# A change to a kernel

A Trainium2 kernel in raw Bass. Each change is traced through the code before it is run; then its result is given, and at the end why.

## The inputs

From the reference program:

~~~python
D_MODEL = 1024
BATCH = 1
SEQ = 256
DEPTH = 2
HEAD_DIM = 64
N_SB_HEADS = 12
SB_WIDTH = N_SB_HEADS * HEAD_DIM
N_MEM_HEADS = 4
MEM_WIDTH = N_MEM_HEADS * HEAD_DIM
MEM_TOKENS = 256
MIX_WIDTH = SB_WIDTH + MEM_WIDTH
POOL_WINDOWS = (2, 4, 8, 16)
N_POOL_GROUPS = len(POOL_WINDOWS)
POOL_WIDTH = SB_WIDTH
POOL_GROUP = POOL_WIDTH // N_POOL_GROUPS
D_FF = -(-8 * D_MODEL // (3 * 256)) * 256
SB_BLOCK = 128
N_A_LAYERS = DEPTH // 2
N_B_LAYERS = DEPTH - N_A_LAYERS
EPS = 1e-6
DEPTH_2 = 1
N_HEADS_A = 8
N_IDX_HEADS = 8
IDX_DIM = 32
TOPK_TOKENS = 256
N_HEADS_B = 8
N_KV_GROUPS_B = 2
HEADS_PER_GROUP = N_HEADS_B // N_KV_GROUPS_B
CMP_BLOCK = 32
CMP_STRIDE = 16
CMP_HIDDEN = 128
SLC_BLOCK = 64
N_SLC_BLOCKS = 16
WINDOW = 512
FORCED_SCORE = 1.0e4
N_BUCKETS = 32
MAX_DISTANCE = 128
D_FF_2 = 4 * D_MODEL
Q_BLOCK_A = 128
Q_BLOCK_B = 64
W_QA = N_HEADS_A * HEAD_DIM
W_KA = HEAD_DIM
W_VA = HEAD_DIM
W_QI = N_IDX_HEADS * IDX_DIM
W_KI = IDX_DIM
W_WI = N_IDX_HEADS
def setup_inputs(seed=0):
    out = dict(first_inputs(seed))
    for name, value in second_inputs(seed + 1).items():
        if name != "x":
            out[name + "_2"] = value
    return out
def setup_inputs(seed=0):
    import zlib
    import numpy as np
    out = dict(_drawn_inputs(seed))
    spreads = {}
    factors = {'mem_norm': 8.0,
     'kv_norm': 2.841,
     'b_norm_mix': 4.897,
     'norm_mix_2': 3.283,
     'cmp_pe_k_2': 8.0,
     'cmp_pe_v_2': 3.078,
     'norm_mlp_2': 3.141,
     'norm_final_2': 2.727}
    for name, (base, spread) in spreads.items():
        noise = np.random.default_rng([zlib.crc32(name.encode()), seed]).standard_normal(out[name].shape)
        drawn = base * np.exp(spread * noise) if base else spread * noise
        out[name] = __import__('jax').numpy.asarray(drawn.astype(out[name].dtype))
    for name, factor in factors.items():
        out[name] = (out[name] * factor).astype(out[name].dtype)
    return out
~~~

## The kernel

This version passes the check below. Parts that the changes do not touch are left out, as marked.

~~~python
from contextlib import ExitStack
import numpy as np
import concourse.bass as bass
from concourse import mybir
S = 256
D = 1024
P = 128
KC = D // P
FF1 = 2816
FF2 = 4096
SB = 768
HD = 64
UNIT = 2048
NRAW = 4
# ... lines 15 to 19 left out
C_QA, C_KA, C_VA, C_QI, C_KI, C_WI, C_QB, C_KVB, C_GB = 0, 512, 576, 640, 896, 928, 936, 1448, 2216
C_KC, C_VC, C_KS, C_VS, C_KW, C_VW = (C_KVB + 128 * n for n in range(6))
# ... lines 22 to 26 left out
U0, G0, EMPTIED_BY, PAIR = {}, {}, [], []
_u = 0
for _n, _c, _g, _e in JOBS:
    U0[_n], G0[_n] = _u, len(EMPTIED_BY)
# ... lines 31 to 40 left out
NORMS = ["a_mix", "mem", "a_ffn", "b_mix", "b_ffn", "final1", "mix2", "mlp2", "final2"]
NORM = {n: i for i, n in enumerate(NORMS)}
SET = {n: i for i, n in enumerate(["a_mix", "mem", "a_ffn", "b_mix", "b_ffn", "mix2", "branches", "mlp2"])}
# ... lines 44 to 46 left out
def build(nc, A):
# ... lines 48 to 50 left out
    with ctx:
        def sem(name):
            return ctx.enter_context(nc.semaphore(name))
# ... lines 54 to 60 left out
        w_lo = place("w_lo", NRAW * UNIT, f32r)
        raw = place("raw", NRAW * UNIT, at=0)
        w_hi = place("w_hi", NRAW * UNIT, f32r)
        x_sb = place("x_sb", 2 * D)
# ... lines 65 to 76 left out
        xn = place("xn", 2 * D)
# ... lines 78 to 88 left out
        gates = place("gates", 2 * 2 * D, at=r2)
        mlp_a = place("mlp_a", 2 * 1024, at=r2)
        mlp_b = place("mlp_b", 2 * 1024, at=work_b)
        gfin = place("gfin", D, at=work_b)
# ... lines 93 to 99 left out
        projA = over("projA", 2 * D)
        memx = over("memx", 2 * D)
# ... lines 102 to 113 left out
        qB = over("qB", 2 * D)
# ... lines 115 to 120 left out
        sb_neg_r = place("sb_neg_r", 384, f32r, at=cur["at"])
        cur["at"] += 384
        memPB = over("memPB", 4 * 512)
        cur["at"] = r1
        strip = over("strip", 16 * 384)
        front = over("front", 2 * W_FRONT)
        TT = over("TT", 16 * S)
        prob = over("prob", 3 * 384)
# ... lines 129 to 134 stand in the diff
                                                                  "pool_loaded", "out_stored"))
        s_tabp, s_tab, s_tabd, s_strip = sem("table_product"), sem("table_copied"), sem("table_stored"), sem("strips_loaded")
        s_gamT, s_gam = sem("gamma_transposed"), sem("gamma_copied")
        s_ssq, s_rst, s_half, s_sig = sem("squares_summed"), sem("rms_inverted"), sem("half_multiplied"), sem("gates_ready")
        s_tp, s_nhi, s_nlo = sem("normed_transposed"), sem("normed_hi"), sem("normed_lo")
        s_dve, s_act = sem("dve_chain"), sem("act_chain")
        s_gfin, s_tin, s_sbc = sem("final_gamma_loaded"), sem("table_inputs_loaded"), sem("sb_consts_loaded")
        s_pool, s_poolc, s_grp = sem("pooled"), sem("pooled_copied"), sem("grouped")
        s_ghi, s_glo = sem("grouped_hi"), sem("grouped_lo")
        s_qk, s_qkc = sem("qk_transposed"), sem("qk_copied")
        s_lg, s_m, s_e, s_p = sem("logits"), sem("row_max"), sem("exps"), sem("probs")
        s_pt, s_ptc, s_pv = sem("probs_transposed"), sem("probsT_copied"), sem("values_mixed")
        s_ohi, s_olo = sem("pair_hi"), sem("pair_lo")
        s_z, s_abs, s_sbe, s_sbl, s_tri, s_wt, s_sbpv = (sem(n) for n in ("sb_scores", "sb_negated", "sb_log1p",
            "sb_softplus", "sb_summed", "sb_weights", "sb_mixed"))
        s_neg, s_qkd, s_ptd = sem("sb_mask_rounded"), sem("qk_copied_dve"), sem("probsT_copied_dve")
        s_sg, s_hb, s_ht, s_hhi, s_hlo = (sem(n) for n in ("gate_act", "hidden", "hidden_transposed",
                                                         "hidden_hi", "hidden_lo"))
        s_x2p, s_x2h, s_x2, s_gel, s_cmpp, s_cmpc = (sem(n) for n in ("cmp_tokens", "cmp_hi", "cmp_lo",
            "cmp_gelu", "cmp_kv", "cmp_kv_copied"))
        s_uarg, s_tanh = sem("gelu_arg"), sem("gelu_tanh")
        s_clg, s_clm, s_cex, s_cp, s_cpt, s_cptc = (sem(n) for n in ("cmp_logits", "cmp_shifted", "cmp_exps",
            "cmp_probs", "cmp_probsT", "cmp_probsT_copied"))
        s_gb, s_ix, s_rl, s_ac = (sem(n) for n in ("head_gates", "index_products", "index_relu",
                                                       "index_summed"))
        s_mx = sem("branches_mixed")
        s_sel = sem("selection_ready")
        s_idr = sem("identity_rounded")
        s_fin = sem("final_rows")
        s_ind = sem("cmp_inputs_loaded")
        s_gm = sem("gated_product")
        s_peT, s_pec, s_x2t = sem("embeddings_transposed"), sem("embeddings_copied"), sem("cmp_tokens_transposed")
        def tok(t, cols, T):
            return t[:, T * cols:(T + 1) * cols]
# ... lines 169 to 176 left out
        def ring(t, u):
            return t[:, (u % NRAW) * UNIT:(u % NRAW + 1) * UNIT]
# ... lines 179 to 202 left out
        def mem_probsT(h, lo=0, hi=512):
            return (pb, pt)[h // 2][:, 512 * (h % 2) + lo:512 * (h % 2) + hi]
        def sb_half(t, p, e, lo=0, hi=384):
            return t[:, 768 * (p % 2) + 384 * e + lo:768 * (p % 2) + 384 * e + hi]
        block = ctx.enter_context(nc.Block())
        PASSES = ((0, 0), (0, 1), (1, 0))
        @block.sync
# ... lines 210 to 217 stand in the diff
                sp.dma_start(ring(raw, us)[:, 0:n], src).then_inc(s_raw[us % NRAW], 16)
            def job(name, lo=0, hi=None):
                for j in range(lo, hi or dict((n, c) for n, c, _, _ in JOBS)[name]):
                    load(U0[name] + j, 0, A[name][j * P:(j + 1) * P, :])
            def job_loop(name, lo, n):
# ... lines 223 to 229 stand in the diff
            sp.dma_start(poolM[:, :], A["pool"]).then_inc(s_pin, 16)
            sp.dma_start(wgrp[0:96, :].rearrange("p (c n) -> p c n", c=8),
                         A["a_w_group"].rearrange("g (c p) n -> p (g c) n", p=96)).then_inc(s_pin, 16)
            sp.dma_start(relb[0:32, :], A["rel_bias_2"]).then_inc(s_tin, 16)
            sp.dma_start(onehot[0:33, :], A["onehot"]).then_inc(s_tin, 16)
            for name in ("mem_a", "mem_b", "a_out"):
                job(name)
            sp.dma_start(sbc[:, :], A["sb_consts"]).then_inc(s_sbc, 16)
            job("a_gu", 0, 2)
            job_loop("a_gu", 2, 5)
            for name in ("a_down", "kv", "q", "b_out"):
                job(name)
            job("b_gu", 0, 2)
            job_loop("b_gu", 2, 5)
            for name in ("b_down", "front"):
                job(name)
            load(U0["front_rest"], 0, A["front_rest"], 8 * 192)
            for name in ("cmp", "gates", "branch_a", "branch_b", "out2"):
                job(name)
            job_loop("up2", 0, 4)
            job_loop("down2", 0, 4)
            for T in range(2):
                sp.wait_ge(s_fin, T + 2)
                sp.dma_start(A["out"][T * P:(T + 1) * P, :], tok(xn, D, T)).then_inc(s_out, 16)
            sp.wait_ge(s_out, 32)
        @block.gpsimd
        def _(pool):
            pool.wait_ge(s_tab, 1)
            pool.dma_start(A["table"], stage[0:16, 0:512]).then_inc(s_tabd, 16)
            pool.wait_ge(s_mm, U0["b_down"] + 1)
            pool.dma_start(gfin[:, :], A["final_norm"].partition_broadcast(P)).then_inc(s_gfin, 16)
            pool.wait_ge(s_mm, U0["b_down"] + 11)
            pool.wait_ge(s_tabd, 16)
            pool.dma_start(strip[:, :].rearrange("p (h c) -> p h c", h=16),
                           bass.AP(A["table"].tensor, 0, [[1, P], [512, 16], [1, 384]])).then_inc(s_strip, 16)
            pool.dma_start(caus[:, :], A["causal"]).then_inc(s_strip, 16)
            for n, kv in enumerate(("k", "v")):
                pool.dma_start(per[16 * n:16 * n + 16, :], A[f"cmp_pe_{kv}_2"].rearrange("(j r) d -> j (r d)", r=2))\
                    .then_inc(s_ind, 16)
                pool.dma_start(w2[:, HD * n:HD * n + HD], A[f"cmp_w2_{kv}_2"]).then_inc(s_ind, 16)
            pool.wait_ge(s_mm, U0["down2"] + 1)
            pool.dma_start(gfin[:, :], A["norm_final_2"].partition_broadcast(P)).then_inc(s_gfin, 16)
        @block.scalar
        def _(act):
            A_ = nc.scalar.activation
# ... lines 275 to 279 left out
            def split_hi(us, i=0, n=UNIT):
                act.wait_ge(s_raw[us % NRAW], 16 * (us // NRAW + 1) + 16 * i)
                if not (isinstance(i, int) and us + 4 * i < NRAW):
                    act.wait_ge(s_mm, 4 * i + us - NRAW + 1)
                A_(ring(w_hi, us)[:, 0:n], ring(raw, us)[:, 0:n], ACT.Copy).then_inc(s_hi, 1)
            def split_job(name, n):
                for j in range(n):
                    split_hi(U0[name] + j)
            def squares(name, src, nb):
                for T in range(2):
                    ins = A_(tok(xn, D, T)[:, 512 * nb:512 * nb + 512], tok(src, D, T)[:, 512 * nb:512 * nb + 512],
                             ACT.Square, accum_out=ssq[:, 2 * nb + T:2 * nb + T + 1])
                if nb:
                    ins.then_inc(s_ssq, 1)
            def transposed_hi(k, dsts, banks):
                for r in banks:
                    act.wait_ge(s_tp, 4 * k + r + 1)
                    for j in range(2):
                        for g, hi in dsts:
                            c = 2 * r + j
                            src = bank(4 + r, S * j, S * j + S)
                            if g is None:
                                ins = A_(ch(hi, c), src, ACT.Copy)
                            else:
                                ins = A_(ch(hi, c), src, ACT.Copy, scale=gam[:, g + c:g + c + 1])
                    ins.then_inc(s_nhi, 1)
            def enter_norm(norm, prev, set_, dsts, following):
                split_hi(U0[following])
                split_hi(U0[following] + 1)
                transposed_hi(SET[set_], dsts, (0, 1))
                act.wait_ge(s_gdve, emptied(G0[prev], "dve"))
                squares(norm, x_sb, 0)
                transposed_hi(SET[set_], dsts, (2, 3))
                act.wait_ge(s_gdve, emptied(G0[prev] + 1, "dve"))
                squares(norm, x_sb, 1)
            def mem_exps(stage, h):
                act.wait_ge(s_m, A0[stage] + h + 1)
                for T in range(2):
                    ins = A_(mem_probs(stage, h, S * T, S * T + S), bank(MEM_L[h // 2] + h % 2, S * T, S * T + S), ACT.Exp,
                             bias=m_max[h][:, T:T + 1], accum_out=m_sum[h][:, T:T + 1])
                ins.then_inc(s_e, 1)
            def mem_copy(stage, p):
                act.wait_ge(s_pt, A0[stage] + 2 * p + 1)
                A_(mem_probsT(2 * p), bank(MEM_T[p]), ACT.Copy).then_inc(s_ptc, 1)
            def mem_hi(stage, p):
                pair_hi((O0[stage] + p, 6 + p), s_pv, A0[stage] + 2 * p + 2)
            def pair_hi(end, sem_, val):
                o, c = end
                act.wait_ge(sem_, val)
                A_(ch(m_hi, c), bank(OB + o % 2, 0, S), ACT.Copy).then_inc(s_ohi, 1)
            act.wait_ge(s_cst, 32)
            A_(ident_r[:, :], ident[:, :], ACT.Copy).then_inc(s_idr, 1)
            act.wait_ge(s_gamT, 1)
            A_(gam[:, 0:NGROW], bank(0, 0, NGROW), ACT.Copy).then_inc(s_gam, 1)
            act.wait_ge(s_gam, 1)
            def presplit(name):
                for j in range(2):
                    split_hi(U0[name] + j)
            def rest(name, n):
                for j in range(2, n):
                    split_hi(U0[name] + j)
            def empty_group(g, view, norm, func=ACT.Copy, hi=512):
                act.wait_ge(s_rst, NORM["mix2" if norm == "front" else norm] + 1)
                for T in range(2):
                    ins = A_(view[:, T], bank(2 * PAIR[g] + T, 0, hi), func, scale=rst[norm][:, T:T + 1])
                ins.then_inc(s_gact, 1)
            def both(t, cols, lo, n=512):
# ... lines 347 to 356 stand in the diff
            transposed_hi(k_m, to_m, (0,))
            split_hi(U0["in"] + 2)
            transposed_hi(k_m, to_m, (1,))
            split_hi(U0["in"] + 3)
            transposed_hi(k_m, to_m, (2,))
            split_hi(U0["mem_a"])
            transposed_hi(k_m, to_m, (3,))
            def empty_wide(name, dst, units, norm, then):
                act.wait_ge(s_mm, U0[name] + units)
                empty_group(G0[name], both(dst, D, 0), norm)
                split_hi(then)
                empty_group(G0[name] + 1, both(dst, D, 512), norm)
            empty_wide("in", projA, 4, "a_mix", U0["mem_a"] + 1)
# ... lines 370 to 376 left out
            for r in range(4):
                act.wait_ge(s_pool, r + 1)
                A_(poolT[0:96, 512 * r:512 * r + 512], ps[0:96, 4 + r, :], ACT.Copy).then_inc(s_poolc, 1)
# ... lines 380 to 382 left out
            for c in range(6):
                act.wait_ge(s_grp, c + 1)
                g = 8 * len(GAMMAS) + c
                A_(ch(m_hi, c), bank(c % 4, 0, S), ACT.Copy, scale=gam[:, g:g + 1]).then_inc(s_ghi, 1)
            def q_copy(k, dst, b, scale):
                act.wait_ge(s_qk, k + 1)
                A_(dst, bank(b), ACT.Copy, scale=scale).then_inc(s_qkc, 1)
            act.wait_ge(s_tabp, 1)
            A_(stage[0:16, 0:512], ps[0:16, 6, 0:512], ACT.Copy).then_inc(s_tab, 1)
# ... lines 392 to 402 left out
            def gated_act(name, done, norm):
                act.wait_ge(s_rst, NORM[norm] + 1)
                def body(bs, i, last=False, final=False):
                    b_of = bs + 2 * i
                    if not last:
                        for q in range(1 if final else 2):
                            split_hi(U0[name] + 2 * bs + 2 + q, i)
# ... lines 410 to 412 left out
                        for T in range(2):
                            g0 = 1024 * (bs % 2) + 256 * T
                            ins = A_(mlp_a[:, g0:g0 + 256], bank(2 * PAIR[G0[name] + bs] + T, 0, 256), ACT.Sigmoid,
                                     scale=rst[norm][:, T:T + 1])
                        ins.then_inc(s_sg, 1)
                        if final:
                            split_hi(U0[name] + 2 * bs + 3)
                    if last or not isinstance(b_of, int) or b_of >= 1:
                        b = bs - 1
                        act.wait_ge(s_ht, done + b + 1 + 2 * i)
                        A_(h_hi[:, bass.ds(512 * b + 1024 * i, 512)], bank(4 + b % 2), ACT.Copy).then_inc(s_hhi, 1)
# ... lines 424 to 434 left out
            for j in range(2, 10):
                split_hi(U0["a_down"] + j)
            split_hi(U0["a_down"] + 10)
            enter_norm("b_mix", "a_down", "b_mix", [(GCOL["kv_norm"], a_hi), (GCOL["b_norm_mix"], m_hi)], "kv")
            for b in range(3):
                split_hi(U0["kv"] + 2 * b + 2)
                if b < 2:
                    split_hi(U0["kv"] + 2 * b + 3)
                act.wait_ge(s_mm, U0["kv"] + 2 * b + 2)
                empty_group(G0["kv"] + b, both(kvB, 2 * SB, 512 * b), "b_mix")
            split_hi(U0["q"] + 1)
# ... lines 446 to 449 left out
            split_hi(U0["b_out"])
            split_hi(U0["b_out"] + 1)
            act.wait_ge(s_half, HALF["q"] + 1)
            empty_group(G0["q"], both(qB, D, 0), "b_mix")
            act.preload_act_table_set("natural_log_exp_and_others")
            act.wait_ge(s_sbc, 16)
            A_(sb_neg_r[:, :], sb_neg, ACT.Copy).then_inc(s_neg, 1)
            q_copy(6, ch(qTB, 0, 2), 4, HD ** -0.5)
            act.wait_ge(s_mm, U0["q"] + 4)
            empty_group(G0["q"] + 1, both(qB, D, 512), "b_mix")
            def sb_softplus(p):
                powered = []
                for e in range(2):
# ... lines 463 to 465 left out
                    A_(v, v, ACT.Exp).then_inc(s_act, 1)
                    powered.append(chain[0])
                for e in range(2):
                    act.wait_ge(s_act, powered[e])
                    v = sb_half(sbE, p, e)
                    A_(v, v, ACT.Ln, bias=1.0).then_inc(s_sbe, 1)
            def sb_weights(p):
# ... lines 473 to 475 left out
                A_(sbW[:, 768 * (p % 2):768 * (p % 2) + 768].rearrange("p (z n) -> p z n", z=2),
# ... lines 477 to 507 left out
            for b in range(5):
                us = U0["front"] + 2 * b + 2
# ... lines 510 to 517 left out
                act.wait_ge(s_mm, min(us, U0["cmp"]))
# ... lines 519 to 521 left out
            A_(gb.rearrange("p (t n) -> p t n", t=2), both(front, W_FRONT, C_GB, 24), ACT.Sigmoid).then_inc(s_gb, 1)
            act.preload_act_table(ACT.Exp)
            act.wait_ge(s_peT, 1)
            A_(peT, bank(6, 0, 32), ACT.Copy).then_inc(s_pec, 1)
            act.wait_ge(s_x2p, 1)
            A_(x2h, pb[:, 0:960], ACT.Copy).then_inc(s_x2h, 1)
# ... lines 528 to 530 left out
            def index_relu(h):
# ... lines 532 to 534 left out
                A_(pt[:, 512 * (h % 2):512 * (h % 2) + 512], bank(L0 + h % 2), ACT.Relu).then_inc(s_rl, 1)
# ... lines 536 to 538 left out
            A_(gth, ga2, ACT.Tanh).then_inc(s_tanh, 1)
# ... lines 540 to 543 left out
            A_(vcmp, bank(7, 0, 128), ACT.Copy).then_inc(s_cmpc, 1)
# ... lines 545 to 550 left out
            A_(pc_v, pc_v, ACT.Exp).then_inc(s_cex, 1)
            split_hi(U0["gates"] + 2)
            act.wait_ge(s_cpt, 1)
            A_(pct[:, :], bank(7), ACT.Copy).then_inc(s_cptc, 1)
# ... lines 555 to 557 left out
            for i in range(n + 5):
# ... lines 559 to 568 left out
                if 2 <= i < n + 2:
# ... lines 570 to 572 left out
                    A_(pt[:, 512 * (a % 2):512 * (a % 2) + 384], bank(TB + a % 2, 0, 384), ACT.Copy).then_inc(s_ptc, 1)
# ... lines 574 to 578 left out
            for n in range(2):
                v = both(gates, 2 * D, D * n, D)
                A_(v, v, ACT.Sigmoid).then_inc(s_sig, 1)
# ... lines 582 to 589 left out
            def up2(bs, i, last=False, final=False):
                b_of = bs + 2 * i
                if not last:
                    for q in range(1 if final else 2):
                        split_hi(U0["up2"] + 2 * bs + 2 + q, i)
# ... lines 595 to 597 left out
                    for T in range(2):
                        r0 = 1024 * (bs % 2) + 512 * T
                        ins = A_(mlp_a[:, r0:r0 + 512], bank(2 * PAIR[G0["up2"] + bs] + T), ACT.Relu,
                                 scale=rst["mlp2"][:, T:T + 1])
                    ins.then_inc(s_gact, 1)
                    if final:
                        split_hi(U0["up2"] + 2 * bs + 3)
                if last or not isinstance(b_of, int) or b_of >= 1:
                    b = bs - 1
                    act.wait_ge(s_ht, 22 + b + 1 + 2 * i)
                    A_(h_hi[:, bass.ds(1024 * b + 2048 * i, 1024)],
                       ps[:, 4 + 2 * (b % 2):6 + 2 * (b % 2), :].rearrange("p z n -> p (z n)"), ACT.Copy)\
# ... lines 610 to 619 left out
            for nb in range(2):
                act.wait_ge(s_gdve, emptied(G0["down2"] + nb, "dve"))
                squares("final2", x_sb, nb)
        @block.vector
        def _(dve):
# ... lines 625 to 630 left out
            def split_lo(us, i=0, n=UNIT):
                dve.wait_ge(s_hi, us + 1 + 4 * i)
                V.tensor_tensor(ring(w_lo, us)[:, 0:n], ring(raw, us)[:, 0:n],
                                ring(w_hi, us)[:, 0:n].bitcast(fp32), ALU.subtract).then_inc(s_lo, 1)
            def presplit(name):
                for j in range(2):
                    split_lo(U0[name] + j)
            def rest(name, n):
                for j in range(2, n):
                    split_lo(U0[name] + j)
            def inverse_rms(name):
# ... lines 642 to 644 left out
                link(V.tensor_scalar(var, var, 1.0 / D, EPS, ALU.mult, ALU.add))
# ... lines 646 to 654 left out
            def transposed_lo(k, dsts, banks):
                for r in banks:
                    dve.wait_ge(s_nhi, 4 * k + r + 1)
                    for j in range(2):
                        for g, hi, lo in dsts:
                            c = 2 * r + j
                            src, h = bank(4 + r, S * j, S * j + S), ch(hi, c).bitcast(fp32)
                            if g is None:
                                ins = V.tensor_tensor(ch(lo, c), src, h, ALU.subtract)
                            else:
                                ins = V.scalar_tensor_tensor(ch(lo, c), src, gam[:, g + c:g + c + 1], h,
                                                             ALU.mult, ALU.subtract)
                    ins.then_inc(s_nlo, 1)
            def half_done(name, nb, units):
                if nb == 0:
# ... lines 670 to 672 left out
            def add_to_x(name, units, nb):
                half_done(name, nb, units)
                v = x_sb[:, :].rearrange("p (t n) -> p t n", t=2)[:, :, 512 * nb:512 * nb + 512]
                V.tensor_tensor(v, v, pair_banks(PAIR[G0[name] + nb]), ALU.add).then_inc(s_gdve, 1)
            def enter_norm(norm, prev, units, set_, dsts, following):
                split_lo(U0[following])
                split_lo(U0[following] + 1)
# ... lines 680 to 684 left out
            def pair_lo(end):
                o, c = end
                dve.wait_ge(s_ohi, o + 1)
                V.tensor_tensor(ch(m_lo, c), bank(OB + o % 2, 0, S), ch(m_hi, c).bitcast(fp32),
                                ALU.subtract).then_inc(s_olo, 1)
# ... lines 690 to 709 left out
            V.memset(relb[32:33, :], NEG).then_inc(s_dve, 1)
            V.memset(cw[:, 60:80], 0.0).then_inc(s_dve, 1)
            chain[0] += 2
            link(V.memset(pc[:, :], 0.0))
            dve.wait_ge(s_gam, 1)
            g1, g2 = GCOL["norm_mix_2"], GCOL["final_norm"]
            V.tensor_tensor(gam[:, g1:g1 + 8], gam[:, g1:g1 + 8], gam[:, g2:g2 + 8], ALU.mult).then_inc(s_dve, 1)
# ... lines 717 to 726 stand in the diff
            transposed_lo(k_m, to_m, (1,))
            split_lo(U0["in"] + 3)
            transposed_lo(k_m, to_m, (2,))
            split_lo(U0["mem_a"])
            transposed_lo(k_m, to_m, (3,))
            split_lo(U0["mem_a"] + 1)
            inverse_rms("mem").then_inc(s_rst, 1)
            presplit("mem_b")
            presplit("a_out")
            for c in range(6):
                dve.wait_ge(s_ghi, c + 1)
                g = 8 * len(GAMMAS) + c
                V.scalar_tensor_tensor(ch(m_lo, c), bank(c % 4, 0, S), gam[:, g:g + 1], ch(m_hi, c).bitcast(fp32),
                                       ALU.mult, ALU.subtract).then_inc(s_glo, 1)
# ... lines 741 to 753 left out
            def gated_dve(name, done, norm):
                def body(bs, i, last=False, final=False):
                    b_of = bs + 2 * i
                    if not last:
                        for q in range(1 if final else 2):
                            split_lo(U0[name] + 2 * bs + 2 + q, i)
# ... lines 760 to 762 left out
                        def times(dst, lo, sem_):
# ... lines 764 to 767 left out
                            ins.then_inc(sem_, 1)
# ... lines 769 to 773 left out
                        if final:
                            split_lo(U0[name] + 2 * bs + 3)
                    if last or not isinstance(b_of, int) or b_of >= 1:
# ... lines 777 to 779 left out
                        V.tensor_tensor(h_lo[:, cols], bank(4 + b % 2), h_hi[:, cols].bitcast(fp32), ALU.subtract)\
# ... lines 781 to 848 left out
            def final_rows(name, dst, load_no, sem_):
                dve.wait_ge(s_gfin, 16 * load_no)
                for T in range(2):
                    ins = V.scalar_tensor_tensor(tok(dst, D, T), tok(x_sb, D, T), rst[name][:, T:T + 1], gfin[:, :],
# ... lines 853 to 880 left out
            V.tensor_tensor(x2l, pb[:, 0:960], x2h.bitcast(fp32), ALU.subtract).then_inc(s_x2, 1)
# ... lines 882 to 926 left out
            V.tensor_tensor(pc_v, pc_v, per_row(cmx), ALU.subtract).then_inc(s_clm, 1)
# ... lines 928 to 935 left out
            split_lo(U0["gates"] + 2)
            split_lo(U0["gates"] + 3)
# ... lines 938 to 941 left out
            for i in range(n + 5):
# ... lines 943 to 985 left out
                if i in GATE_SPLIT:
                    split_lo(U0["gates"] + GATE_SPLIT[i])
            gv = gates[:, :].rearrange("p (t n) -> p t n", t=2)
            split_lo(U0["branch_b"])
            dve.wait_ge(s_mm, U0["branch_a"] + 2)
            dve.wait_ge(s_sig, 1)
            for nb in range(2):
                v = gv[:, :, 512 * nb:512 * nb + 512]
                V.tensor_tensor(v, v, pair_banks(PAIR[G0["branch_a"] + nb]), ALU.mult).then_inc(s_gdve, 1)
            split_lo(U0["branch_b"] + 1)
            split_lo(U0["out2"])
            dve.wait_ge(s_sig, 2)
            for nb in range(2):
                half_done("branch_b", nb, 2)
                va = gv[:, :, 512 * nb:512 * nb + 512]
                vb = gv[:, :, D + 512 * nb:D + 512 * nb + 512]
                V.tensor_tensor(vb, vb, pair_banks(PAIR[G0["branch_b"] + nb]), ALU.mult).then_inc(s_gdve, 1)
                dve.wait_ge(s_gdve, emptied(G0["branch_b"] + nb, "dve"))
                V.tensor_tensor(va, va, vb, ALU.add).then_inc(s_mx, 1)
                if nb:
                    split_lo(U0["out2"] + 1)
                transposed_lo(SET["branches"], [(None, a_hi, a_lo)], (2 * nb, 2 * nb + 1))
            rest("out2", 4)
            enter_norm("mlp2", "out2", 4, "mlp2", [(GCOL["norm_mlp_2"], a_hi, a_lo)], "up2")
            def up2(bs, i, last=False, final=False):
                b_of = bs + 2 * i
                if not last:
                    for q in range(1 if final else 2):
                        split_lo(U0["up2"] + 2 * bs + 2 + q, i)
# ... lines 1015 to 1020 left out
                    if final:
                        split_lo(U0["up2"] + 2 * bs + 3)
                if last or not isinstance(b_of, int) or b_of >= 1:
# ... lines 1024 to 1026 left out
                    V.tensor_tensor(h_lo[:, cols], ps[:, 4 + 2 * (b % 2):6 + 2 * (b % 2), :].rearrange("p z n -> p (z n)"),
                                    h_hi[:, cols].bitcast(fp32), ALU.subtract).then_inc(s_hlo, 1)
# ... lines 1029 to 1042 left out
        def _(pe):
            MM = nc.tensor.matmul
            def group_free(g):
                before = [h for h in range(g) if PAIR[h] == PAIR[g]]
                if before:
                    e = EMPTIED_BY[before[-1]]
                    pe.wait_ge(s_gact if e == "act" else s_gdve, emptied(before[-1], e))
            def mult_pieces(us, pieces, parts, first, last, before=None, need=None):
                wp = [ring(t, us) for t in (w_hi, w_lo)]
                for n, (c, b, wd, off) in enumerate(pieces):
                    if before and n in before:
                        before[n]()
                    if need:
                        need(c)
                    for pn, (ap_, wp_) in enumerate(PASSES):
                        for T in range(2):
                            ins = MM(ps[:, b + T, 0:wd], chT(parts[ap_], c, T), wp[wp_][:, off:off + wd],
                                     start=(c == first and pn == 0), stop=(c == last and pn == 2))
                return ins
            def block_unit(us, i, q, g, parts, wd=512, nk=4, before=None, need=None):
# ... lines 1063 to 1069 stand in the diff
                    return mult_pieces(U0[name] + j, [(c0 + 2 * j + k, 2 * PAIR[g + nb], 512, D * k + 512 * nb)
                                                      for k in ks], parts, *lim, need=need)
                group_free(g)
                first_j = 0
                if between:
                    pe.wait_ge(s_lo, U0[name] + 1)
                    columns(0, 0)
                    between()
                    group_free(g + 1)
                    columns(0, 1).then_inc(s_mm, 1)
                    first_j = 1
                def right_free(also):
                    def call():
                        group_free(g + 1)
# ... lines 1084 to 1096 stand in the diff
                        columns(j, 0).then_inc(s_half, 1)
                        columns(j, 1, (0,))
                        if tail:
                            tail()
                        columns(j, 1, (1,)).then_inc(s_mm, 1)
                    else:
                        mult_pieces(us, pieces, parts, *lim, before=calls, need=need)\
                            .then_inc(s_mm, 1)
                if last_j < n:
                    pe.wait_ge(s_lo, U0[name] + n - 1)
                    columns(n - 2, 0)
                    columns(n - 2, 1, (0,))
                    pe.wait_ge(s_lo, U0[name] + n)
# ... lines 1110 to 1112 left out
                    if tail:
                        tail()
                    columns(n - 1, 1, (1,)).then_inc(s_mm, 1)
            def block_job(name, n, parts, before=None, need=None):
                for b in range(n):
                    group_free(G0[name] + b)
                    for q in range(2):
                        block_unit(U0[name] + 2 * b + q, 0, q, G0[name] + b, parts,
                                   before=before if b + q == 0 else None, need=need if b == 0 else None)
            def normed(set_):
                seen = set()
                def need(c):
                    if c // 2 not in seen:
                        seen.add(c // 2)
                        pe.wait_ge(s_nlo, 4 * SET[set_] + c // 2 + 1)
                return need
            def flips(src, banks):
                for r in banks:
                    for j in range(2):
                        c = 2 * r + j
                        for T in range(2):
                            ins = nc.tensor.transpose(bank(4 + r, S * j + P * T, S * j + P * T + P),
                                                      src(T)[:, P * c:P * c + P], ident[:, :])
                    ins.then_inc(s_tp, 1)
            def x_flips(prev, nb):
                def call():
                    pe.wait_ge(s_gdve, emptied(G0[prev] + nb, "dve"))
                    flips(lambda T: tok(x_sb, D, T), (2 * nb, 2 * nb + 1))
                return call
# ... lines 1142 to 1149 stand in the diff
                    pe.wait_ge(s_mem, 16)
# ... lines 1151 to 1157 stand in the diff
            for r in range(4):
                for c in (2 * r, 2 * r + 1):
                    o = S * (c % 2)
                    for T in range(2):
                        m0 = 1024 * T + S * (c // 2)
                        ins = MM(ps[0:96, 4 + r, o + P * T:o + S], tok(projA, D, T)[:, 96 * c:96 * c + 96],
                                 poolM[:, m0 + P * T:m0 + S], start=(T == 0), stop=(T == 1))
                ins.then_inc(s_pool, 1)
# ... lines 1166 to 1193 left out
            two_chunks(4, lambda c, T: tok(projA, D, T)[:, SB + P * c:SB + P * c + P])
            two_chunks(5, mem_keys(0))
            def mem_logits(stage, p, qT, mkT):
                for T in range(2):
                    for e in range(2):
                        r = slice(64 * e, 64 * e + 64)
# ... lines 1200 to 1239 left out
            wide_job("a_out", 4, MH, tail=x_flips("a_out", 0))
            def gated_pe(name, done, set_, prev):
                need = normed(set_)
                def mult(bs, i):
# ... lines 1244 to 1249 left out
                    for q in range(2):
                        block_unit(U0[name] + 2 * bs + q, i, q, G0[name] + bs, AH,
                                   before={2: x_flips(prev, 1)} if start and q == 0 else None,
                                   need=need if start else None)
# ... lines 1254 to 1279 left out
            wide_job("a_down", 11, HH, need=hidden(0), between=a_last_flip, tail=x_flips("a_down", 0))
            block_job("kv", 3, AH, before={2: x_flips("a_down", 1)}, need=normed("b_mix"))
            srcs = {"q": lambda c, T: tok(qB, D, T)[:, P * c:P * c + P],
                    "k": lambda c, T: tok(kvB, 2 * SB, T)[:, P * c:P * c + P], "m": mem_keys(1)}
            def b_round(r, after):
                def call():
                    pe.wait_ge(s_gact, after)
                    t, c0 = B_ROUNDS[r]
                    two_chunks(4 + (r if r < 4 else r % 2), lambda c, T: srcs[t](c0 + c, T))
# ... lines 1289 to 1381 left out
            for r in range(8):
# ... lines 1383 to 1389 left out
                if r < 5:
                    c0 = (C_QA, C_QA + 256, C_QB, C_QB + 256, C_QI)[r]
# ... lines 1392 to 1395 left out
                else:
                    c0 = (C_KS, C_KW)[r - 6]
                    flip64(b, 0, c0)
                    flip64(b, S, c0 + HD).then_inc(s_qk, 1)
            pe.wait_ge(s_x2, 1)
            pe.wait_ge(s_qkc, 15)
            for n in range(2):
                us = U0["cmp"] + n
                pe.wait_ge(s_lo, us + 1)
# ... lines 1405 to 1411 left out
            def index_products(h):
# ... lines 1413 to 1415 left out
                for T in range(2):
                    c0 = S * (8 + h // 4) + P * T
                    ins = MM(bank(L0 + h % 2, S * T, S * T + S), TT[r, c0:c0 + P], TT[r, 11 * S:12 * S],
# ... lines 1419 to 1436 left out
            for T in range(2):
                for h in range(8):
                    c0 = 60 * T + 15 * (h // 2)
                    r = slice(64 * (h % 2), 64 * (h % 2) + 64)
                    ins = MM(bank(4 + h % 2, c0, c0 + 15), q_head(4, h, T), kcmpT[r, 15 * (h // 4):15 * (h // 4) + 15],
                             start=True, stop=True)
            ins.then_inc(s_clg, 1)
            block_job("gates", 1, AH)
# ... lines 1445 to 1451 left out
            def gate_piece(n):
                u, k = 2 + n // 4, n % 4
                us, g = U0["gates"] + u, G0["gates"] + u // 2
                if n % 8 == 0:
                    group_free(g)
                if k == 0:
                    pe.wait_ge(s_lo, us + 1)
                ins = mult_pieces(us, [(4 * (u % 2) + k, 2 * PAIR[g], 512, 512 * k)], AH, 0, KC - 1)
# ... lines 1460 to 1463 left out
            for i in range(n + 3):
# ... lines 1465 to 1489 left out
                if i >= 3:
# ... lines 1491 to 1501 left out
                    v = [tok(front, W_FRONT, T)[:, u["v"]:u["v"] + HD] for T in range(2)]
# ... lines 1503 to 1505 left out
            wide_job("branch_a", 2, MH)
            def mix_flips(nb):
                def call():
                    pe.wait_ge(s_mx, nb + 1)
                    flips(lambda T: tok(gates, 2 * D, T), (2 * nb, 2 * nb + 1))
                return call
            wide_job("branch_b", 2, MH, c0=4, tail=mix_flips(0))
            wide_job("out2", 4, AH, before={0: {2: mix_flips(1)}}, need=normed("branches"), tail=x_flips("out2", 0))
            up_need = normed("mlp2")
            def up_mult(bs, i):
# ... lines 1516 to 1521 left out
                for q in range(2):
                    block_unit(U0["up2"] + 2 * bs + q, i, q, G0["up2"] + bs, AH,
                               before={2: x_flips("out2", 1)} if start and q == 0 else None,
                               need=up_need if start else None)
# ... lines 1526 to 1535 left out
                ins.then_inc(s_ht, 1)
            up_mult(0, 0)
            up_mult(1, 0)
            up_flip(0, 0)
            with pe.Fori(0, 3) as i:
                up_mult(2, i)
                up_flip(1, i)
                up_mult(3, i)
# ... lines 1544 to 1549 stand in the diff
def units_of(o0, chunk0, heads):
    out = []
    for h, branches in enumerate(heads):
        for n, b in enumerate(branches):
            end = h % 2 == 1 and n == len(branches) - 1
            out.append({"bias": None, "sel": False, "gate": None, "cmp": False, "head": h, "first": n == 0,
                        "last": n == len(branches) - 1, "pair": (o0 + h // 2, h % 2 == 0 and n == 0),
                        "end": (o0 + h // 2, chunk0 + h // 2) if end else None, **b})
# ... lines 1558 to 1594 left out
def kernel(**inputs):
# ... lines 1596 to 1598 left out
    arrays, A = {}, {}
    def give(name, a):
        a = np.ascontiguousarray(a)
        arrays[f"in_{name}"] = a
        A[name] = nc.dram_tensor(f"in_{name}", a.shape, mybir.dt.from_np(a.dtype), kind="ExternalInput").ap()
    raw = {n: np.asarray(a) for n, a in inputs.items()}
    def wide(w):
        return w.reshape(-1, 2, P, D).transpose(0, 2, 1, 3).reshape(-1, UNIT)
    def blocks(w):
        return w.reshape(2, 4, P, -1, 512).transpose(3, 0, 2, 1, 4).reshape(-1, UNIT)
    def gated(w):
        return w.reshape(2, 4, P, 2, -1, 256).transpose(4, 0, 2, 1, 3, 5).reshape(-1, UNIT)
    w_in_2 = raw["w_in_2"][0]
    for name, w in (("mem_a", blocks(raw["a_w_mem_kv"][0])), ("mem_b", blocks(raw["b_w_mem_kv"][0])),
                    ("in", wide(raw["a_w_in"][0])), ("a_out", wide(raw["a_w_out"][0])),
                    ("a_gu", gated(raw["a_w_gu"][0])), ("a_down", wide(raw["a_w_down"][0])),
                    ("kv", blocks(raw["w_kv"])), ("q", wide(raw["b_w_q"][0])), ("b_out", wide(raw["b_w_out"][0])),
                    ("b_gu", gated(raw["b_w_gu"][0])), ("b_down", wide(raw["b_w_down"][0])),
                    ("front", blocks(w_in_2[:, 0:2048])),
                    ("front_rest", w_in_2[:, 2048:W_FRONT].reshape(KC, P, 192).transpose(1, 0, 2).reshape(P, -1)),
                    ("cmp", np.concatenate([raw[f"cmp_w1_{k}_2"][0].reshape(16, P, P).transpose(1, 0, 2)
                                            .reshape(P, UNIT) for k in "kv"], axis=0)),
                    ("gates", blocks(w_in_2[:, W_FRONT:])), ("branch_a", wide(raw["w_branch_a_2"][0])),
                    ("branch_b", wide(raw["w_branch_b_2"][0])), ("out2", wide(raw["w_out_2"][0])),
                    ("up2", blocks(raw["w_mlp_in_2"][0])), ("down2", wide(raw["w_mlp_out_2"][0]))):
        give(name, w)
    for n in ("x", "mem", "a_w_group", "cmp_pe_k_2", "cmp_w2_k_2", "cmp_pe_v_2", "cmp_w2_v_2"):
        give(n, raw[n][0])
    for n in ("final_norm", "norm_final_2", "rel_bias_2"):
        give(n, raw[n])
    give("gamma_rows", np.concatenate([raw[n].reshape(-1, P) for n in GAMMAS + ["a_scale"]], axis=0))
    for n, a in _constants().items():
        give(n, a)
    A["table"] = nc.dram_tensor("distance_table", (16, 512), mybir.dt.float32).ap()
    A["out"] = nc.dram_tensor("out_0", (S, D), mybir.dt.float32, kind="ExternalOutput").ap()
    build(nc, A)
    r = _run(nc, [arrays], core_ids=[0])
    return r.results[0]["out_0"].reshape(1, S, D)
~~~

## The check

Each version is built for the chip and then run in the instruction-level simulator with its race detector on. The run must end, and the outputs must be finite and agree with the reference within bounds. A version can fail by a data race, a semaphore race, a deadlock, NaN or inf, wrong values, a read of memory that it has not written, or a refusal by the build. The simulator fills memory that was never written with NaN and refuses most reads of bytes that still belong to an earlier tile.

## Change 1, to the kernel above

~~~diff
--- before.py
+++ after.py
@@ -129,6 +129,7 @@
         ps = ctx.enter_context(nc.psum_tensor("ps", [P, 8, 512], fp32))
         L0, TB, OB = 4, 6, 2
         s_raw = [sem(f"raw_loaded{i}") for i in range(NRAW)]
+        s_xl, s_inl, s_inh, s_ino = sem("x_left_loaded"), sem("first_half_loaded"), sem("first_parts_hi"), sem("first_parts_lo")
         s_hi, s_lo, s_mm = sem("hi_split"), sem("lo_split"), sem("unit_multiplied")
         s_gact, s_gdve = sem("groups_emptied_act"), sem("groups_emptied_dve")
         s_x, s_mem, s_cst, s_pin, s_out = (sem(n) for n in ("x_loaded", "mem_loaded", "consts_loaded",
@@ -210,8 +211,18 @@
         def _(sp):
             sp.dma_start(ident[:, :], A["ident"]).then_inc(s_cst, 16)
             sp.dma_start(gamrow[0:NGROW, :], A["gamma_rows"]).then_inc(s_cst, 16)
-            sp.dma_start(x_sb[:, :].rearrange("p (t d) -> p t d", t=2),
-                         A["x"].rearrange("(t p) d -> p t d", p=P)).then_inc(s_x, 16)
+            def x_half(nb):
+                sp.dma_start(x_sb[:, :].rearrange("p (t d) -> p t d", t=2)[:, :, 512 * nb:512 * nb + 512],
+                             A["x"].rearrange("(t p) d -> p t d", p=P)[:, :, 512 * nb:512 * nb + 512])\
+                    .then_inc((s_xl, s_x)[nb], 16)
+            def in_half(nb, sem_):
+                sp.dma_start(raw[:, 0:UNIT].rearrange("p (k n) -> p k n", k=2)[:, :, 512 * nb:512 * nb + 512],
+                             A["in"][0:P, :].rearrange("p (k n) -> p k n", k=2)[:, :, 512 * nb:512 * nb + 512])\
+                    .then_inc(sem_, 16)
+            x_half(0)
+            in_half(0, s_inl)
+            x_half(1)
+            in_half(1, s_raw[0])
             def load(us, i, src, n=UNIT):
                 if not (isinstance(i, int) and us + 4 * i < NRAW):
                     sp.wait_ge(s_mm, 4 * i + us - NRAW + 1)
@@ -223,7 +234,7 @@
                 with sp.Fori(0, n) as i:
                     for j in range(lo, lo + 4):
                         load(U0[name] + j, i, A[name][bass.ds(P * j + 4 * P * i, P), :])
-            job("in", 0, 2)
+            job("in", 1, 2)
             sp.dma_start(memx[:, :].rearrange("p (t d) -> p t d", t=2),
                          A["mem"].rearrange("(t p) d -> p t d", p=P)).then_inc(s_mem, 16)
             job("in", 2, 4)
@@ -347,10 +358,20 @@
                 return t[:, 0:2 * cols].rearrange("p (t n) -> p t n", t=2)[:, :, lo:lo + n]
             k_x, k_m = SET["a_mix"], SET["mem"]
             to_a, to_m = [(GCOL["a_norm_mix"], a_hi)], [(GCOL["mem_norm"], m_hi)]
-            transposed_hi(k_x, to_a, range(3))
-            split_hi(U0["in"])
-            transposed_hi(k_x, to_a, (3,))
+            def part_hi(n):
+                if n % 2 == 0:
+                    act.wait_ge(*((s_raw[0], 16) if n else (s_inl, 16)))
+                v = slice(FIRST_PARTS[n], FIRST_PARTS[n] + 512)
+                A_(w_hi[:, v], raw[:, v], ACT.Copy).then_inc(s_hi if n == 3 else s_inh, 1)
+            transposed_hi(k_x, to_a, (0,))
+            part_hi(0)
+            part_hi(1)
+            transposed_hi(k_x, to_a, (1,))
+            part_hi(2)
+            part_hi(3)
             split_hi(U0["in"] + 1)
+            transposed_hi(k_x, to_a, (2, 3))
+            act.wait_ge(s_xl, 16)
             act.wait_ge(s_x, 16)
             squares("a_mix", x_sb, 0)
             squares("a_mix", x_sb, 1)
@@ -717,10 +738,19 @@
             chain[0] += 1
             k_x, k_m = SET["a_mix"], SET["mem"]
             to_a, to_m = [(GCOL["a_norm_mix"], a_hi, a_lo)], [(GCOL["mem_norm"], m_hi, m_lo)]
-            transposed_lo(k_x, to_a, range(3))
-            split_lo(U0["in"])
-            transposed_lo(k_x, to_a, (3,))
+            def part_lo(n):
+                dve.wait_ge(*((s_hi, 1) if n == 3 else (s_inh, n + 1)))
+                v = slice(FIRST_PARTS[n], FIRST_PARTS[n] + 512)
+                V.tensor_tensor(w_lo[:, v], raw[:, v], w_hi[:, v].bitcast(fp32), ALU.subtract)\
+                    .then_inc(s_lo if n == 3 else s_ino, 1)
+            transposed_lo(k_x, to_a, (0,))
+            part_lo(0)
+            part_lo(1)
+            transposed_lo(k_x, to_a, (1,))
+            part_lo(2)
+            part_lo(3)
             split_lo(U0["in"] + 1)
+            transposed_lo(k_x, to_a, (2, 3))
             inverse_rms("a_mix").then_inc(s_rst, 1)
             transposed_lo(k_m, to_m, (0,))
             split_lo(U0["in"] + 2)
@@ -1063,7 +1093,8 @@
                 pe.wait_ge(s_lo, us + 1 + 4 * i)
                 mult_pieces(us, [(nk * q + k, 2 * PAIR[g], wd, wd * k) for k in range(nk)], parts, 0, KC - 1,
                             before, need).then_inc(s_mm, 1)
-            def wide_job(name, n, parts, c0=0, before=None, need=None, tail=None, between=None):
+            def wide_job(name, n, parts, c0=0, before=None, need=None, tail=None, between=None,
+                         in_parts=False):
                 g = G0[name]
                 lim = (c0, c0 + 2 * n - 1)
                 def columns(j, nb, ks=(0, 1)):
@@ -1084,13 +1115,22 @@
                         if also:
                             also()
                     return call
+                def part_ready(n, also):
+                    def call():
+                        pe.wait_ge(*((s_lo, 1) if n == 3 else (s_ino, n + 1)))
+                        if also:
+                            also()
+                    return call
                 last_j = n - 2 if name in HALF and n > 2 else n
                 for j in range(first_j, last_j):
                     us = U0[name] + j
-                    pe.wait_ge(s_lo, us + 1)
+                    if not (j == 0 and in_parts):
+                        pe.wait_ge(s_lo, us + 1)
                     pieces = [(c0 + 2 * j + k, 2 * PAIR[g + nb], 512, D * k + 512 * nb)
                               for nb in range(2) for k in range(2)]
                     calls = dict(before.get(j, {})) if before else {}
+                    if j == 0 and in_parts:
+                        calls = {n: part_ready(n, calls.get(n)) for n in range(4)}
                     if j == 0:
                         calls[2] = right_free(calls.get(2))
                     if j == n - 1 and name in HALF:
@@ -1142,8 +1182,9 @@
             MH, AH, HH = (m_hi, m_lo), (a_hi, a_lo), (h_hi, h_lo)
             pe.wait_ge(s_cst, 32)
             nc.tensor.transpose(bank(0, 0, NGROW), gamrow[0:NGROW, :], ident[0:NGROW, 0:NGROW]).then_inc(s_gamT, 1)
-            pe.wait_ge(s_x, 16)
-            flips(lambda T: tok(x_sb, D, T), range(4))
+            for nb in range(2):
+                pe.wait_ge((s_xl, s_x)[nb], 16)
+                flips(lambda T: tok(x_sb, D, T), (2 * nb, 2 * nb + 1))
             pe.wait_ge(s_gam, 1)
             def mem_flip(r):
                 def call():
@@ -1151,7 +1192,8 @@
                     pe.wait_ge(s_nlo, 4 * SET["a_mix"] + r + 1)
                     flips(lambda T: tok(memx, D, T), (r,))
                 return call
-            wide_job("in", 4, AH, before={r: {3: mem_flip(r)} for r in range(4)}, need=normed("a_mix"))
+            wide_job("in", 4, AH, before={r: {3: mem_flip(r)} for r in range(4)}, need=normed("a_mix"),
+                     in_parts=True)
             block_job("mem_a", 1, MH, need=normed("mem"))
             pe.wait_ge(s_pin, 32)
             pe.wait_ge(s_gact, emptied(G0["in"] + 1, "act"))
@@ -1544,6 +1586,7 @@
                 up_flip(2, i)
             wide_job("down2", 16, HH, need=lambda c: pe.wait_ge(s_hlo, 22 + c // 4 + 1),
                      between=lambda: up_flip(7, 0))
+FIRST_PARTS = (0, 1024, 512, 1536)
 B_ROUNDS = [("k", 0), ("k", 2), ("k", 4), ("m", 0), ("q", 0), ("q", 2), ("q", 4), ("q", 6)]
 SB_BANK, MEM_L, MEM_T = (6, 0, 4), (6, 0), (4, 6)
 CAUSAL = ((0, 128), (128, 384))
~~~

### Trace

1. The hunks in order.
- Semaphores: adds s_xl, s_inl, s_inh, s_ino.
- Sync engine: splits the x load by columns (s_xl left, s_x right) and the load of "in" unit 0 by columns (s_inl left, s_raw[0] right).
- Sync engine: job("in", 0, 2) becomes job("in", 1, 2).
- Scalar engine: splits unit 0 in four 512-column parts into w_hi, interleaved with transposed_hi, and waits for both x halves before squares.
- Vector engine: the mirror of that into w_lo.
- wide_job: gains in_parts and part_ready, and drops the single s_lo wait for j == 0.
- PE start: flips x in two halves.
- The "in" call passes in_parts=True, and FIRST_PARTS = (0, 1024, 512, 1536) is added.

2. x halves. x_half(0) writes columns 0:512 of both token tiles, and x_half(1) writes 512:1024. PE runs `pe.wait_ge((s_xl, s_x)[nb], 16)` and then flips banks index (2*nb, 2*nb+1). For nb=0, r is 0,1, so c is 0..3 and the flips read columns 0:512. For nb=1, c is 4..7 and they read 512:1024. Each read is inside the half just waited for. Destinations are PSUM banks 4,5 and then 6,7, as before, and s_tp still goes 1..4 in order. The scalar engine waits for s_xl and s_x before `squares("a_mix", x_sb, 0)`. The later writer of x_sb, add_to_x, follows products that PE issued after waiting for both halves.

3. Unit 0 geometry. The raw view is "(k n)" with k=2, so n=1024. in_half(0) fills raw 0:512 and 1024:1536. in_half(1) fills 512:1024 and 1536:2048. Parts n=0,1 start at 0 and 1024 (left), and n=2,3 at 512 and 1536 (right). part_hi waits for s_inl 16 at n=0 and for s_raw[0] 16 at n=2. Parts 1 and 3 follow those waits on the same queue. The source uses rows 0:128 of A["in"] with the same column view. The old load of unit 0 put the same rows at slot 0, which requires U0["in"] = 0. JOBS is left out, but unit 0 was the first weight load and its loader skipped the s_mm wait only for us < 4, which agrees.

4. Do counts on s_raw[0] still hold? One DMA now adds 16 for unit 0. The next, unit 4, is issued after `sp.wait_ge(s_mm, 1)`. Its split waits for 16 * (4 // 4 + 1) = 32. s_inl and s_xl each get exactly one DMA. The Trainium skill warns that two in-flight DMAs sharing one semaphore can meet a wait early. Each half has its own semaphore, so no wait here is open to mixed increments. The left half's landing precedes unit 4's overwrite through s_inl, s_inh, s_ino and s_mm.

5. Hi and lo counts. part_hi increments s_inh for n=0,1,2 (values 1,2,3) and s_hi for n=3 (value 1). The following split_hi of unit 1 makes s_hi 2, which split_lo(1) wants as us + 1 = 2. part_lo waits for s_inh 1,2,3 and then s_hi 1. It raises s_ino to 1,2,3 and then s_lo to 1. split_lo(1) makes s_lo 2. Later totals are unchanged.

6. Do w_lo and raw share bytes? raw is placed `at=0` right after w_lo, and the code before w_lo is left out, so sharing is likely. Take it as shared. part_lo(0) writes bytes of columns 0:512 after s_inh 1, meaning the scalar read of that part is done. Meanwhile in_half(1) may still be writing 512:1024 and 1536:2048, and the scalar engine may be reading part 1 at 1024:1536. All these ranges are disjoint. part_lo(1) writes 1024:1536 after s_inh 2. part_lo(2) writes 512:1024 after s_inh 3, so that half had landed. part_lo(3) comes after s_hi 1. In-place elementwise subtraction has the same access pattern on input and output, as split_lo has. No overlap is left open.

7. PE unit 0. pieces with c0=0, j=0 are n=0 (nb 0, k 0, offset 0), n=1 (nb 0, k 1, offset 1024), n=2 (nb 1, k 0, offset 512) and n=3 (offset 1536). These match FIRST_PARTS. calls starts as {3: mem_flip(0)}. The comprehension gives {0..3: part_ready}, with part 3 wrapping mem_flip(0). Then calls[2] = right_free(part_ready 2), which runs group_free and then the s_ino wait. mult_pieces runs `before[n]()` before the matmuls of piece n. The waits are s_ino 1,2,3 and then s_lo 1, so each w_lo part is ready, and the w_hi part too, through part_lo. Comprehension n and parameter n are local, so wide_job's own n=4 survives for last_j and n - 1. Other callers leave in_parts False and keep the s_lo wait.

8. Accumulation: start is set for c == first on pass 0 per piece and bank pair. Pieces, their order and flags are unaltered. Banks 0..3 take products. The gamma transpose used bank 0, and PE still waits for s_gam before it.

9. Does the new order deadlock?
- Scalar: s_tp 1, s_inl, s_tp 2, s_raw[0], s_raw[1], s_tp 3 and 4, s_xl, s_x. All come from DMAs that wait on nothing and PE flips that run before unit 0.
- Vector: s_nhi 1, s_inh 1,2, s_nhi 2, s_inh 3, s_hi 1, s_hi 2, s_nhi 3,4, then s_ssq. Every one is supplied by the scalar order above.
- PE: unit 0 needs s_nlo 1, and mem_flip(0) needs s_mem and s_nlo 1. Unit 1 needs s_nlo 2, unit 2 needs 3, unit 3 needs 4. The vector engine gives nlo 1,2 before s_lo 2, and nlo 3,4 right after it.
- The memory transposed_hi then waits for s_tp 5, which mem_flip(0) supplies. The mem DMA is issued after unit 1 with no wait. The chain has no cycle.

10. PSUM banks. The scalar engine reads bank 4+r and increments s_nhi, then the vector engine reads it. mem_flip(r) rewrites bank 4+r only after s_nlo r+1. With transposed_hi of (2, 3) later, the scalar engine may read bank 6 or 7 while PE writes banks 0..3 or mem_flip(0) writes bank 4: different banks. Could mem_flip(1) hit bank 5 early? It waits for s_nlo 2, after both readers. The two engines never meet in one bank.

11. Legality. The new activations and subtractions are SBUF to SBUF with the dtypes of split_hi and split_lo (w_hi read through bitcast). The DMA views are 128 partitions by 2 by 512 with a contiguous last dimension. Printed semaphores total about 90, plus four, below the 256 on the core, of which some are reserved. FIRST_PARTS is a module name read only when build runs. No SBUF is added. gam is complete before transposed_hi(0), by the unchanged `act.wait_ge(s_gam, 1)`.

12. Weighing. No fault was met. The riskiest new access is the matmul of piece 2 reading w_lo 512:1024 before the unit's s_lo count, closed by `pe.wait_ge(*((s_lo, 1) if n == 3 else (s_ino, n + 1)))`. Next is the in-place part_lo beside in_half(1), closed by disjoint columns. The residual risk lies in left-out lines. The forecast is a pass.

Verdict before the run: it passes the check (chance of passing: 93 in 100).

### Result

The version passed the check. It also gave the right result on a Trainium2 chip.

## Why change 1 passed

A near version failed with a semaphore race:

~~~text
SemaphoreRace: PE (I-3134) waits for semaphore $112 x_loaded >= 16, which can be met by SP (I-109) (incremented it to 16) and also by SP (I-111) (incremented it to 32): on hardware the wait may pass after either.
~~~

From that version to this one:

~~~diff
--- before.py
+++ after.py
@@ -130,5 +130,5 @@
         L0, TB, OB = 4, 6, 2
         s_raw = [sem(f"raw_loaded{i}") for i in range(NRAW)]
-        s_inl, s_inh, s_ino = sem("first_half_loaded"), sem("first_parts_hi"), sem("first_parts_lo")
+        s_xl, s_inl, s_inh, s_ino = sem("x_left_loaded"), sem("first_half_loaded"), sem("first_parts_hi"), sem("first_parts_lo")
         s_hi, s_lo, s_mm = sem("hi_split"), sem("lo_split"), sem("unit_multiplied")
         s_gact, s_gdve = sem("groups_emptied_act"), sem("groups_emptied_dve")
@@ -214,5 +214,6 @@
             def x_half(nb):
                 sp.dma_start(x_sb[:, :].rearrange("p (t d) -> p t d", t=2)[:, :, 512 * nb:512 * nb + 512],
-                             A["x"].rearrange("(t p) d -> p t d", p=P)[:, :, 512 * nb:512 * nb + 512]).then_inc(s_x, 16)
+                             A["x"].rearrange("(t p) d -> p t d", p=P)[:, :, 512 * nb:512 * nb + 512])\
+                    .then_inc((s_xl, s_x)[nb], 16)
             def in_half(nb, sem_):
                 sp.dma_start(raw[:, 0:UNIT].rearrange("p (k n) -> p k n", k=2)[:, :, 512 * nb:512 * nb + 512],
@@ -371,5 +372,6 @@
             split_hi(U0["in"] + 1)
             transposed_hi(k_x, to_a, (2, 3))
-            act.wait_ge(s_x, 32)
+            act.wait_ge(s_xl, 16)
+            act.wait_ge(s_x, 16)
             squares("a_mix", x_sb, 0)
             squares("a_mix", x_sb, 1)
@@ -1182,5 +1184,5 @@
             nc.tensor.transpose(bank(0, 0, NGROW), gamrow[0:NGROW, :], ident[0:NGROW, 0:NGROW]).then_inc(s_gamT, 1)
             for nb in range(2):
-                pe.wait_ge(s_x, 16 * nb + 16)
+                pe.wait_ge((s_xl, s_x)[nb], 16)
                 flips(lambda T: tok(x_sb, D, T), (2 * nb, 2 * nb + 1))
             pe.wait_ge(s_gam, 1)
~~~

The place most easily broken is the split load of x. Two DMAs from the sync queue fill the left and right columns, and PE starts the left flips before the right half need have landed. The near version put both on s_x and let PE wait for `16 * nb + 16`. The message says PE's wait for x_loaded >= 16 can be met by I-109 or by I-111. The message does not say which columns each id loads, but in the near version the two x halves are the only DMAs of the sync queue that increment s_x, so they are I-109 (left) and I-111 (right). The Trainium skill gives the rule: the DMA engines used finish independently and each posts +1, so increments of a second DMA in flight can fill the count before the first has landed, and issue order on one queue is no substitute.

Here `.then_inc((s_xl, s_x)[nb], 16)` gives each half its own semaphore. `pe.wait_ge((s_xl, s_x)[nb], 16)` can be met only by the full count of the half that the flips read, and the scalar engine waits for both before `squares("a_mix", x_sb, 0)`. The unit 0 halves follow the same rule with s_inl and s_raw[0]. The product is held per part by `pe.wait_ge(*((s_lo, 1) if n == 3 else (s_ino, n + 1)))`. The version also gave the right result on the chip.

The trace in hindsight. The forecast was right. Steps 2 and 4 decided it: one semaphore per x half, then one per half of unit 0, with the skill's warning on shared semaphores cited. Recounts agree: unit 4 waits for s_mm 1 and 32 on s_raw[0]; the first memory transposed_hi waits for s_tp 5; the printed semaphores come to 94 with the four new ones. Step 12 ranked the w_lo part read as riskiest, while the near version failed at the x wait that step 2 had closed. Step 3 inferred U0["in"] = 0, step 6 assumed that raw and w_lo share bytes, and step 8 took banks 0..3 without PAIR printed. The pass fits all three but proves only that no fault followed.

To carry over. When one DMA load is split so that a consumer can start on the first piece, check that each wait for a partial load has a semaphore that no other DMA increments, unless that increment is ordered after the wait or after the increments that the wait counts.
